# A change to a kernel

A Trainium2 kernel in Tile. Each change is traced through the code before it is run; then its result is given, and at the end why.

## The inputs

From the reference program:

~~~python
D_MODEL = 1024
BATCH = 1
SEQ = 512
DEPTH = 2
HEAD_DIM = 64
A_HEADS = 4
A_CONFIGS = ((128, 1), (512, 4), (2048, 16))
A_ROPE_DIMS = HEAD_DIM // 4
ROPE_THETA = 500000.0
B_Q_HEADS = 8
B_KV_HEADS = 2
B_AXIAL_THETA = 10000.0
C_HEADS = 4
C_ROWS_MAX = 8
C_COLS = 16
GRID_W = 64
Q_BLOCK = 128
D_FF = 4 * D_MODEL
A_WIDTH = A_HEADS * HEAD_DIM
B_Q_WIDTH = B_Q_HEADS * HEAD_DIM
B_KV_WIDTH = B_KV_HEADS * HEAD_DIM
C_WIDTH = C_HEADS * HEAD_DIM
N_BRANCHES = 3
QKV_COLS = 3 * A_WIDTH + B_Q_WIDTH + 2 * B_KV_WIDTH + 3 * C_WIDTH
IN_COLS = QKV_COLS + N_BRANCHES * D_MODEL
DEEPNORM_ALPHA = (2 * DEPTH) ** 0.25
DEEPNORM_BETA = (8 * DEPTH) ** -0.25
LN_EPS = 1e-5
RMS_EPS = 1e-6
NEG_INF = -1e30
kernel_name = "hybrid_dilated_axial_neighbourhood_encoder"
_drawn_inputs = setup_inputs
def setup_inputs(seed: int = 0) -> dict:
    key = jax.random.key(seed)
    ks = jax.random.split(key, 16)
    f32 = jnp.float32
    def normal(k, shape, scale):
        return jax.random.normal(k, shape, f32) * scale
    x = normal(ks[0], (BATCH, SEQ, D_MODEL), 1.0)
    w_in = normal(ks[1], (DEPTH, D_MODEL, IN_COLS), D_MODEL ** -0.5)
    b_gate = normal(ks[2], (DEPTH, N_BRANCHES * D_MODEL), 0.02)
    q_norm_b = 1.0 + normal(ks[3], (DEPTH, HEAD_DIM), 0.02)
    k_norm_b = 1.0 + normal(ks[4], (DEPTH, HEAD_DIM), 0.02)
    rpb_c = normal(ks[5], (DEPTH, C_HEADS, 2 * C_ROWS_MAX - 1, 2 * C_COLS - 1), 0.1)
    w_branch_a = normal(ks[6], (DEPTH, A_WIDTH, D_MODEL), A_WIDTH ** -0.5 * DEEPNORM_BETA)
    w_branch_b = normal(ks[7], (DEPTH, B_Q_WIDTH, D_MODEL), B_Q_WIDTH ** -0.5 * DEEPNORM_BETA)
    w_branch_c = normal(ks[8], (DEPTH, C_WIDTH, D_MODEL), C_WIDTH ** -0.5 * DEEPNORM_BETA)
    w_out = normal(ks[9], (DEPTH, D_MODEL, D_MODEL), D_MODEL ** -0.5 * DEEPNORM_BETA)
    ln1_g = 1.0 + normal(ks[10], (DEPTH, D_MODEL), 0.02)
    ln1_b = normal(ks[11], (DEPTH, D_MODEL), 0.02)
    w_up = normal(ks[12], (DEPTH, D_MODEL, D_FF), D_MODEL ** -0.5)
    w_down = normal(ks[13], (DEPTH, D_FF, D_MODEL), D_FF ** -0.5 * DEEPNORM_BETA)
    ln2_g = 1.0 + normal(ks[14], (DEPTH, D_MODEL), 0.02)
    ln2_b = normal(ks[15], (DEPTH, D_MODEL), 0.02)
    return {"x": x, "w_in": w_in, "b_gate": b_gate, "q_norm_b": q_norm_b,
            "k_norm_b": k_norm_b, "rpb_c": rpb_c, "w_branch_a": w_branch_a,
            "w_branch_b": w_branch_b, "w_branch_c": w_branch_c, "w_out": w_out,
            "ln1_g": ln1_g, "ln1_b": ln1_b, "w_up": w_up, "w_down": w_down,
            "ln2_g": ln2_g, "ln2_b": ln2_b}
def setup_inputs(seed=0):
    import zlib
    import numpy as np
    out = dict(_drawn_inputs(seed))
    spreads = {}
    factors = {'b_gate': 8.0, 'q_norm_b': 8.0, 'k_norm_b': 8.0, 'rpb_c': 8.0, 'w_branch_b': 2.82}
    for name, (base, spread) in spreads.items():
        noise = np.random.default_rng([zlib.crc32(name.encode()), seed]).standard_normal(out[name].shape)
        drawn = base * np.exp(spread * noise) if base else spread * noise
        out[name] = __import__('jax').numpy.asarray(drawn.astype(out[name].dtype))
    for name, factor in factors.items():
        out[name] = (out[name] * factor).astype(out[name].dtype)
    return out
~~~

## The kernel

This version passes the check below. Parts that the changes do not touch are left out, as marked.

~~~python
from collections import deque
from contextlib import ExitStack, nullcontext
import numpy as np
import concourse.bass as bass
import concourse.tile as tile
from concourse import mybir
from concourse._compat import with_exitstack
from concourse.masks import make_identity
F32 = mybir.dt.float32
F32R = mybir.dt.float32r
AF = mybir.ActivationFunctionType
ALU = mybir.AluOpType
AX = mybir.AxisListType
P = 128
L = 2
S = 512
D = 1024
FF = 4096
KB = D // P
TB = S // P
HD = 64
GRID_W = 64
ROWS = S // GRID_W
CC = 16
RAWS = 2
NEG = -1e30
ALPHA = (2 * L) ** 0.25
LN_EPS = 1e-5
RMS_EPS = 1e-6
SCALE = HD ** -0.5
A_CONFIGS = ((128, 1), (512, 4), (2048, 16))
C_KEYS = {0: (0, 2), 1: (0, 3), 2: (1, 4), 3: (2, 4)}
C_OFF = {0: 0, 1: 256, 2: 640, 3: 1024}
C_WID = 1280
LINE = 16
class Split:
    def __init__(self, hi, lo):
        self.hi, self.lo = hi, lo
    def __getitem__(self, i):
        return Split(self.hi[i], self.lo[i])
    def map(self, f):
        return Split(f(self.hi), f(self.lo))
class Work:
    def __init__(self):
        self.queue = deque()
        self.owed = 0.0
    def add(self, *generators):
        self.queue.extend(generators)
    def step(self):
        try:
            return next(self.queue[0])
        except StopIteration:
            self.queue.popleft()
            return 0
    def pump(self, cost):
        self.owed += cost
        while self.queue and self.owed > 0:
            c = self.step()
            if c is None:
                break
            self.owed -= c
        self.owed = min(self.owed, 0.0)
    def finish(self, generator):
        while generator in self.queue:
            if self.step() is None:
                raise RuntimeError("blocked")
    def flush(self):
        while self.queue:
            if self.step() is None:
                raise RuntimeError("blocked")
class Chores:
    def __init__(self):
        self.queue = []
        self.turn = 0
    def add(self, generator):
        self.queue.append([generator, 0])
    def step(self, waits):
        for c in self.queue:
            if waits and c[1] > self.turn:
                continue
            try:
# ... lines 82 to 89 left out
    def pump(self):
        self.turn += 1
        self.step(True)
        if len(self.queue) > 2:
            self.step(True)
    def flush(self):
        while self.queue:
            if not self.step(False):
                raise RuntimeError("blocked")
@with_exitstack
def encoder(ctx: ExitStack, tc: tile.TileContext, x, x_t, w_qkv, w_c, w_gate, b_gate, qn, kn, rpb,
# ... lines 101 to 103 left out
    const = ctx.enter_context(tc.tile_pool(name="const", bufs=1))
    wts = ctx.enter_context(tc.tile_pool(name="wts", bufs=1))
    glob = ctx.enter_context(tc.tile_pool(name="glob", bufs=1))
    dram = ctx.enter_context(tc.tile_pool(name="dram", bufs=1, space=bass.MemoryType.DRAM))
    edge = ctx.enter_context(tc.tile_pool(name="edge", bufs=1, side="right"))
    edge.tile([P, LINE // 2], F32, name="edge")
    psum = ctx.enter_context(tc.tile_pool(name="psum", bufs=8, space=bass.MemoryType.PSUM))
    def bank(name):
        return psum.tile([P, 512], F32, tag="ps", name=name)
    def f32(ap):
        return ap.bitcast(F32)
    ident = const.tile([P, P], F32, name="ident")
    make_identity(nc, ident)
    nhalf = const.tile([P, 16], F32, name="nhalf")
    nc.vector.memset(nhalf, -0.5)
    def mm3(ps, lhs, rhs, start, stop):
        nc.tensor.matmul(ps, lhs.hi, rhs.hi, start=start, stop=False)
        nc.tensor.matmul(ps, lhs.hi, rhs.lo, start=False, stop=False)
        nc.tensor.matmul(ps, lhs.lo, rhs.hi, start=False, stop=stop)
    extra = [None]
    def cuts(i):
        return [slice(0, 512), slice(512, 1024)] if i < 2 else [slice(None)]
    class Stream:
        def __init__(self):
            self.todo, self.issued, self.ready = deque(), deque(), deque()
            self.used = [0, 0]
            self.turn, self.burst = 0, 1
            self.split_count = self.issue_count = 0
        def plan(self, srcs, more=None):
            more = more or [0] * len(srcs)
            self.todo.extend(zip(srcs, more))
        def split(self):
            raw, more, _ = self.issued.popleft()
            pool, n = (extra[0], 3) if more else (wts, 5)
            self.used[more] += 1
            hi = pool.tile([P, 1024], F32R, tag="whi", name="whi", bufs=n)
            lo = pool.tile([P, 1024], F32R, tag="wlo", name="wlo", bufs=n)
            for s in cuts(self.split_count):
                nc.scalar.activation(hi[:, s], raw[:, s], AF.Copy)
                nc.vector.tensor_tensor(lo[:, s], raw[:, s], f32(hi[:, s]), op=ALU.subtract)
            self.split_count += 1
            w = Split(hi, lo)
            w.more = more
            self.ready.append(w)
        def issue(self):
            while self.todo and len(self.issued) < RAWS:
                src, more = self.todo.popleft()
                raw = wts.tile([P, 1024], F32, tag="raw", name="raw", bufs=RAWS)
                for s in cuts(self.issue_count):
                    nc.sync.dma_start(raw[:, s], src[:, s])
                self.issue_count += 1
                self.issued.append((raw, more, self.turn))
        def advance(self):
            self.turn += 1
            n = self.burst
            while n and self.issued and self.issued[0][2] < self.turn:
                more = self.issued[0][1]
                if self.used[more] == (5, 3)[more]:
                    break
                self.split()
                n -= 1
            self.issue()
        def take(self, k):
            if not self.ready:
                self.issue()
                self.split()
            w = self.ready.popleft()
            self.advance()
            v = w.map(lambda t: t.rearrange("p (k n) -> p k n", k=k))
            v.more = w.more
            return v
        def free(self, w):
            self.used[w.more] -= 1
    stream = Stream()
    def split_psum(dst, ps, scale=None):
        if scale is None:
            nc.scalar.activation(dst.hi, ps, AF.Copy)
            nc.vector.tensor_tensor(dst.lo, ps, f32(dst.hi), op=ALU.subtract)
        else:
            nc.scalar.activation(dst.hi, ps, AF.Copy, scale=scale)
            nc.vector.scalar_tensor_tensor(dst.lo, ps, scale, f32(dst.hi), op0=ALU.mult, op1=ALU.subtract)
    xT = Split(glob.tile([P, TB, KB, P], F32R, name="xTh"), glob.tile([P, TB, KB, P], F32R, name="xTl"))
    def transpose_in(tb, row):
        for g in range(2):
            ps = bank("pst")
            for j in range(4):
                k = 4 * g + j
                nc.tensor.transpose(ps[:, j * P:(j + 1) * P], row[:, k * P:(k + 1) * P], ident)
            split_psum(xT[:, tb, 4 * g:4 * g + 4], ps.rearrange("p (a b) -> p a b", a=4))
    def load_x(pool, src):
        xs = []
        for tb in range(TB):
            t = pool.tile([P, D], F32, tag=f"x{tb}", name="x")
            nc.sync.dma_start(t, src[tb * P:(tb + 1) * P, :])
            xs.append(t)
        return xs
    def add_stats(pool, z, ps, n, scale, st):
        s = slice(n * 512, (n + 1) * 512)
        nc.vector.scalar_tensor_tensor(z[:, s], z[:, s], scale, ps, op0=ALU.mult, op1=ALU.add)
        if st is not None:
            nc.vector.bn_stats(st[:, n], z[:, s])
    def layer_norm(pool, z, st, gb, after=None):
        mv = pool.tile([P, LINE], F32, tag="mv", name="mv", bufs=4)[:, :2]
        nc.vector.bn_aggr(mv, st.rearrange("p a b -> p (a b)"))
        ve = pool.tile([P, LINE], F32, tag="ve", name="ve", bufs=4)[:, :2]
        nc.vector.tensor_scalar(ve[:, :1], mv[:, 1:2], LN_EPS, None, op0=ALU.add)
        nc.gpsimd.tensor_tensor(ve[:, 1:], ve[:, :1], nhalf[:, :1], op=ALU.pow)
        nc.vector.scalar_tensor_tensor(z, z, mv[:, 0:1], gb[:, 0], op0=ALU.subtract, op1=ALU.mult)
        for s in (slice(0, 512), slice(512, 1024)):
            nc.vector.scalar_tensor_tensor(z[:, s], z[:, s], ve[:, 1:], gb[:, 1, s], op0=ALU.mult, op1=ALU.add)
            if after:
                after(s)
    def stats_tile(pool):
        return pool.tile([P, LINE], F32, tag="st", name="st", bufs=4)[:, :12].rearrange("p (a b) -> p a b", a=2)
    def load_gb(pool, g, b):
        t = pool.tile([P, 2, D], F32, tag="gb", name="gb", bufs=1)
        for i, v in enumerate((g, b)):
            nc.sync.dma_start(t[:, i], bass.AP(tensor=v.tensor, offset=v.offset, ap=[[0, P], [1, D]]))
        return t
    ropea = const.tile([P, 2, TB, 16], F32, name="ropea")
    ropeb = const.tile([P, 2, TB, HD], F32, name="ropeb")
    def by_columns(t):
        return t.rearrange("p (r q c) -> p q r c", r=ROWS, q=TB, c=CC)
    def blocks(t):
        return t.rearrange("p (q r c) -> p q r c", r=ROWS, q=TB, c=CC)
    def as_is(t):
        return t
    def attention(l, keep, qk, open_heads):
        work = Work()
        V, raws = {}, {}
        flags = set()
        chores = Chores()
        def value_tile():
            return pool.tile([P, TB, 2, 2 * HD], F32R, tag="v", name="v", bufs=3)
        def put_value(v, ps):
            split_psum(Split(v[..., :HD], v[..., HD:]), ps)
        def raw_tile(name, n):
            raws[name] = qk.tile([P, TB, n], F32, tag="rw", name="rw", bufs=1)
        def project(n, evac, cost, before=None, order=None):
            per = 1024 // n
            nw = KB // per
            w, ps = [], {}
            order = order or [(tb, i) for tb in range(TB) for i in range(nw)]
            for tb, i in order:
                if before:
                    before(tb, i)
                while len(w) <= i:
                    w.append(stream.take(per))
                if i == 0:
                    ps[tb] = bank("psq")[:, :n]
                for j in range(per):
                    k = i * per + j
                    mm3(ps[tb], xT[:, tb, k], w[i][:, j], k == 0, k == KB - 1)
                    yield cost
                if i == nw - 1:
                    if tb == TB - 1:
                        for c in w:
                            stream.free(c)
                    evac(tb, ps[tb])
        def a_qk(tb, ps):
            if tb == 0:
                raw_tile("a", 512)
            nc.scalar.activation(raws["a"][:, tb], ps, AF.Copy)
            v = raws["a"][:, tb].rearrange("p (h d) -> p h d", d=HD)
            x1 = v[:, :, 0:16]
            t1 = qk.tile([P, 8, 16], F32, tag="ra1", name="ra1", bufs=1)
            t2 = qk.tile([P, 8, 16], F32, tag="ra2", name="ra2", bufs=1)
            cos = ropea[:, 0, tb][:, None, :].to_broadcast([P, 8, 16])
            s0 = ropea[:, 1, tb, 0:8][:, None, :].to_broadcast([P, 8, 8])
            s1 = ropea[:, 1, tb, 8:16][:, None, :].to_broadcast([P, 8, 8])
            nc.vector.tensor_tensor(t1, x1, cos, op=ALU.mult)
            nc.vector.tensor_tensor(t2[:, :, 0:8], v[:, :, 8:16], s0, op=ALU.mult)
            nc.vector.tensor_tensor(t2[:, :, 8:16], v[:, :, 0:8], s1, op=ALU.mult)
            nc.vector.tensor_tensor(x1, t1, t2, op=ALU.add)
        def a_v(tb, ps):
            if tb == 0:
                V["a"] = [value_tile(), value_tile()]
            for i in range(2):
                put_value(V["a"][i][:, tb], ps[:, i * P:(i + 1) * P].rearrange("p (h d) -> p h d", d=HD))
        def b_kv(tb, ps):
            if tb == 0:
                assert "a1" in flags
                raw_tile("b", 640)
                V["b"] = value_tile()
            nc.scalar.activation(raws["b"][:, tb, 512:], ps[:, :P], AF.Copy)
            put_value(V["b"][:, tb], ps[:, P:].rearrange("p (h d) -> p h d", d=HD))
        def b_q(tb, ps):
            nc.scalar.activation(raws["b"][:, tb, :512], ps, AF.Copy)
            chores.add(norm_rotate(tb))
        def norm_rotate(tb):
            raw = raws["b"][:, tb]
            r = raw.rearrange("p (h d) -> p h d", d=HD)
            sq = pool.tile([P, 10, HD], F32, tag="sq", name="sq", bufs=2)
            nc.scalar.activation(sq, r, AF.Square)
            cs = pool.tile([P, 2, 2, HD], F32, tag="cs", name="cs", bufs=1)
            nc.vector.tensor_tensor(cs, gqk, ropeb[:, :, tb][:, None].to_broadcast([P, 2, 2, HD]), op=ALU.mult)
            yield 1
            ss = pool.tile([P, 2, LINE], F32, tag="ss", name="ss", bufs=2)[:, :, :10]
# ... lines 302 to 306 left out
            t2 = pool.tile([P, 10, HD], F32, tag="sq", name="t2", bufs=2)
            spans = ((0, 8), (8, 10))
            for i, (h0, h1) in enumerate(spans):
                r4, t4 = (t[:, h0:h1].rearrange("p h (a b d) -> p h a b d", a=2, b=2) for t in (r, t2))
                sin = cs[:, i, 1].rearrange("p (a b d) -> p a b d", a=2, b=2)
                for b in range(2):
                    nc.gpsimd.tensor_tensor(t4[:, :, :, b], r4[:, :, :, 1 - b],
                                            sin[:, None, :, b].to_broadcast([P, h1 - h0, 2, 16]), op=ALU.mult)
            yield 2
            for i, (h0, h1) in enumerate(spans):
                nc.vector.tensor_tensor(r[:, h0:h1], r[:, h0:h1],
                                        cs[:, i, 0][:, None, :].to_broadcast([P, h1 - h0, HD]), op=ALU.mult)
            nc.vector.tensor_tensor(r, r, t2, op=ALU.add)
            if tb == TB - 1:
                flags.add("b")
        def wide(out, name):
            w = stream.take(KB)
            ps = bank(name)
            out.append(ps)
            for k in range(KB):
                mm3(ps, w[:, k], xT[:, :, k], k == 0, k == KB - 1)
                yield 1
            stream.free(w)
        c_rows = {}
        def c_project(m):
            got = []
            yield from wide(got, "psc")
            c_rows[m] = keep.tile([P, S], F32, tag="t", name="ct", bufs=2)
            nc.scalar.activation(blocks(c_rows[m]), by_columns(got[0]), AF.Copy)
        def c_values(m):
            while m == 0 and "a" not in flags:
                yield None
            V["c", m] = value_tile()
            ps = bank("psv")
            for tb in range(TB):
                nc.tensor.transpose(ps[:, tb * P:(tb + 1) * P], c_rows[m][:, tb * P:(tb + 1) * P], ident)
            put_value(V["c", m], ps.rearrange("p (t h d) -> p t h d", t=TB, d=HD))
            yield 0.5
        pairs = {}
        def transposed(raw, col):
            ps = bank("psk")
            for tb in range(TB):
                nc.tensor.transpose(ps[:, tb * P:(tb + 1) * P], raw[:, tb, col:col + P], ident)
            return ps
        def head_k(ps, h, src=as_is, dst=as_is):
            k = Split(pool.tile([P, S], F32R, tag="kh", name="kh", bufs=3),
                      pool.tile([P, S], F32R, tag="kl", name="kl", bufs=3))
            own = slice(h * HD, (h + 1) * HD)
            for i in (h, 1 - h):
                to = slice(i * HD, (i + 1) * HD)
                nc.scalar.activation(dst(k.hi[to]), src(ps[own]), AF.Copy)
                nc.vector.tensor_tensor(dst(k.lo[to]), src(ps[own]), dst(f32(k.hi[own])), op=ALU.subtract)
            return k
        def head_q(ps, h, src=as_is, dst=as_is):
            q = pool.tile([P, S], F32R, tag="qs", name="qs", bufs=3)
            own, other = (slice(i * HD, (i + 1) * HD) for i in (h, 1 - h))
            nc.scalar.activation(dst(q[own]), src(ps[own]), AF.Copy, scale=SCALE)
            cut = [slice(None)] if src is as_is else [(slice(None), i) for i in range(TB)]
            for i in cut:
                nc.vector.scalar_tensor_tensor(dst(q[other])[i], src(ps[own])[i], SCALE, dst(f32(q[own]))[i],
                                               op0=ALU.mult, op1=ALU.subtract)
            return q
        def c_pair(m):
            got = []
            yield from wide(got, "psc")
            yield from wide(got, "psc")
            chores.add(prepare("c", m, *got, (by_columns, blocks)))
            yield 1
# ... lines 375 to 390 left out
        def make_pair(name, m):
            kt = None
            if name == "a":
                qt, kt = transposed(raws["a"], m * P), transposed(raws["a"], 256 + m * P)
            else:
                if m == 0:
                    kt = transposed(raws["b"], 512)
                qt = transposed(raws["b"], m * P)
            flags.add(f"{name}{m}")
            return prepare(name, m, qt, kt)
        bias = {}
        def load_bias(h):
            bias[h] = pool.tile([P, C_WID], F32, tag="bias", name="bias", bufs=2)
            nc.sync.dma_start(bias[h], rpb[l, h])
        def keys_of(name, qb):
            return C_KEYS[qb] if name == "c" else (0, TB)
        def scores(name, h, qb):
            ks, qs = pairs[name, h // 2]
            q, k = qs[h % 2], ks[h % 2]
            k0, k1 = keys_of(name, qb)
            n = (k1 - k0) * P
            ps = bank("pss")[:, :n]
            nc.tensor.matmul(ps, q[:, qb * P:(qb + 1) * P], k.hi[:, k0 * P:k1 * P], start=True, stop=False)
            nc.tensor.matmul(ps, q[:, qb * P:(qb + 1) * P], k.lo[:, k0 * P:k1 * P], start=False, stop=True)
            p = pool.tile([P, S], F32, tag="p", name="p", bufs=4)[:, :n]
            st = pool.tile([P, LINE], F32, tag="stat", name="stat", bufs=4)
            if name == "b":
                s = ps
                nc.vector.tensor_reduce(st[:, 0:1], ps, axis=AX.X, op=ALU.max)
            else:
                s = p
                add = maska[:, (3 - qb) * P:(3 - qb) * P + S] if name == "a" else bias[h][:, C_OFF[qb]:C_OFF[qb] + n]
                nc.vector.tensor_tensor_reduce(s, ps, add, 1.0, -3e38, ALU.add, ALU.max, st[:, 0:1])
            nc.vector.tensor_scalar(st[:, 1:2], st[:, 0:1], -1.0, None, op0=ALU.mult)
            nc.scalar.activation(p, s, AF.Exp, bias=st[:, 1:2], accum_out=st[:, 2:3])
            def normalize():
                nc.vector.reciprocal(st[:, 3:4], st[:, 2:3])
                (nc.vector if name == "c" else nc.gpsimd).tensor_scalar(p, p, st[:, 3:4], 1.0, op0=ALU.mult, op1=ALU.mult)
            return p, normalize
        pts = {}
        def turn(name, h, qb, p):
            if qb == 0:
                pts["now"] = Split(pool.tile([P, TB, S], F32R, tag="pth", name="pth", bufs=1),
                                   pool.tile([P, TB, S], F32R, tag="ptl", name="ptl", bufs=1))
            pt = pts["now"]
            k0, k1 = keys_of(name, qb)
            n = k1 - k0
            ps = bank("psp")[:, :n * P]
            for j in range(n):
                nc.tensor.transpose(ps[:, j * P:(j + 1) * P], p[:, j * P:(j + 1) * P], ident)
            split_psum(pt[:, k0:k1, qb * P:(qb + 1) * P], ps.rearrange("p (k q) -> p k q", q=P))
        oT = {}
        def values(name, h):
            v = {"a": lambda: V["a"][h // 2][:, :, h % 2], "b": lambda: V["b"][:, :, h // 4],
                 "c": lambda: V["c", h // 2][:, :, h % 2]}[name]()
            pt = pts["now"]
            po = bank("pso")
            order = (1, 2, 0, 3) if name == "c" else range(TB)
            for i, kb in enumerate(order):
                q0, q1 = keys_of(name, kb)
                sl = slice(q0 * P, q1 * P)
                nc.tensor.matmul(po[:, sl], v[:, kb], pt.hi[:, kb, sl], start=i == 0, stop=False, skip_group_check=True)
                nc.tensor.matmul(po[:, sl], v[:, kb], pt.lo[:, kb, sl], start=False, stop=i == TB - 1, skip_group_check=True)
            half = (h % 2) * HD
            if half == 0:
                oT["part"] = pool.tile([P, S], F32, tag="of", name="of", bufs=1)
            of = oT["part"]
            dst, a, b = of[half:half + HD], po[:HD], po[HD:]
            if name == "c":
                dst = by_columns(dst)
                a, b = blocks(a), blocks(b)
            nc.scalar.activation(dst, a, AF.Copy)
            nc.vector.tensor_tensor(dst, dst, b, op=ALU.add)
            if half:
                m = h // 2
                slot = {"a": (0, 1), "c": (2, 3), "b": (4, 0, 1, 2)}[name][m]
                o = Split(keep.tile([P, S], F32R, tag=f"oh{slot}", name="oh", bufs=1),
                          keep.tile([P, S], F32R, tag=f"ol{slot}", name="ol", bufs=1))
                split_psum(o, of)
                oT[name, m] = o
        merged = [None] * KB
        def gate(br, m, out):
            got = []
            yield from wide(got, "psg")
            j = br * KB + m
            nc.scalar.activation(out, got[0], AF.Tanh, bias=hb[:, j:j + 1], scale=0.5)
        def gates_a(ms):
            for m in ms:
                merged[m] = keep.tile([P, S], F32, tag=f"mg{m}", name="mg", bufs=1)
                yield from gate(0, m, merged[m])
        wbr = {}
        def branch(name, m, t):
            nk = 4 if name == "b" else 2
            per = 8 // nk
            if m % per == 0:
                wbr[name] = stream.take(8)
            w = wbr[name]
            ps = bank("psb")
            for k in range(nk):
                mm3(ps, w[:, (m % per) * nk + k], oT[name, k], k == 0, k == nk - 1)
                yield 1
            if m % per == per - 1:
                stream.free(w)
            nc.vector.scalar_tensor_tensor(t, t, 1.0, ps, op0=ALU.add, op1=ALU.mult)
        def branch_a():
            for m in range(KB):
                yield from branch("a", m, merged[m])
        def gated(name, m):
            t = keep.tile([P, S], F32, tag="t", name="t", bufs=2)
            yield from gate({"b": 1, "c": 2}[name], m, t)
            yield from branch(name, m, t)
            nc.gpsimd.tensor_tensor(merged[m], merged[m], t, op=ALU.add)
        def branch_c():
            for m in range(KB):
                yield from gated("c", m)
        g = lambda br, ms: [w_gate[l, br * KB + m] for m in ms]
        stream.plan(g(0, (0, 1)) + [w_qkv[l, i] for i in (10, 11)])
        stream.plan([w_c[l, i] for i in (0, 2, 4, 1, 3)])
        stream.plan([w_qkv[l, i] for i in (6, 7, 8, 9)] + [w_c[l, 5]])
        stream.plan(g(0, range(2, 8)) + [w_ba[l, 0], w_ba[l, 1]])
        for m in range(KB):
            stream.plan(g(2, [m]) + ([w_bc[l, m // 4]] if m % 4 == 0 else []))
        cp = [c_pair(0), c_pair(1)]
        bq = project(512, b_q, 1)
        def before(tb, i):
            if l == 0:
                if i == 0 and tb < 2:
                    late.popleft()()
                if (tb, i) in ((0, 3), (1, 3)):
                    late.popleft()()
            elif i == 0 and tb in (1, 2):
                late.popleft()()
        order = None
        if l == 0:
            order = [(tb, i) for i in range(4) for tb in range(2)] + [(tb, i) for tb in (2, 3) for i in range(4)]
        work.add(project(512, a_qk, 1, before, order))
        with tc.manual_schedule() if l == 0 else nullcontext():
            work.flush()
        pool = open_heads()
        hb = keep.tile([P, 4 * KB], F32, tag="hb", name="hb")[:, :3 * KB]
        nc.sync.dma_start(hb, b_gate[l])
        nc.vector.tensor_scalar(hb, hb, 0.5, None, op0=ALU.mult)
        gqk = pool.tile([P, 2, 2, HD], F32, tag="gqk", name="gqk", bufs=1)
# ... lines 534 to 537 left out
        maska = pool.tile([P, 3 * P + S], F32, tag="bias", name="maska", bufs=2)
# ... lines 539 to 549 left out
        slots = [(name, h, qb) for name, n in (("a", 4), ("c", 4), ("b", 8)) for h in range(n) for qb in range(TB)]
        rate = {"a": 2.1, "c": 2.85, "b": 1.6}
        def need(key):
            if key[:2] == ("c", 0) or key[:2] == ("c", 2):
                work.finish(cp[key[1] // 2])
            if key == ("b", 0):
                work.finish(bq)
            if key[1] % 2 == 0 and (key[0], key[1] // 2) not in pairs:
                if key == ("b", 0) and "b0" not in flags:
                    chores.flush()
                    chores.add(make_pair("b", 0))
                chores.flush()
        probs = deque()
        def ahead(i):
            if i < len(slots):
                nxt = slots[i]
                if nxt[2] == 0:
                    need(nxt[:2])
                p, normalize = scores(*nxt)
                probs.append(p)
                if nxt[2] == TB - 1:
                    flags.add(nxt[0] + "abcdefgh"[nxt[1]])
                return normalize
            return lambda: None
        ahead(0)()
        ahead(1)()
        for i, (name, h, qb) in enumerate(slots):
            normalize = ahead(i + 2)
            chores.pump()
            work.pump(rate[name])
            normalize()
            if qb == 0 and i:
                values(*slots[i - 1][:2])
                if (name, h) == ("a", 2):
                    flags.add("a")
            turn(name, h, qb, probs.popleft())
            if name == "a" and h == 1 and qb == 0:
                chores.add(make_pair("a", 1))
            if qb == 2 and (name, h) in (("a", 3), ("c", 0), ("c", 1)):
                load_bias(1 if name == "a" else h + 2)
            if "b" in flags and "cc" in flags and "b0" not in flags:
                chores.add(make_pair("b", 0))
            if name == "b" and h % 2 == 1 and h < 7 and qb == 0:
                chores.add(make_pair("b", h // 2 + 1))
            chores.pump()
            work.pump(rate[name])
        work.flush()
        stream.plan([a for m in range(KB) for a in g(1, [m]) + ([w_bb[l, m // 2]] if m % 2 == 0 else [])])
        def tail():
            steps = 0
            for m in range(KB):
                for _ in gated("b", m):
                    steps += 1
                    if steps == 4:
                        values(*slots[-1][:2])
                yield merged[m]
        return tail
    def token_major(lhs, n_k, half_done, done, between=None):
        ps = [[bank("psd") for _ in range(2)] for _ in range(TB)]
        held = []
        def step(k, w, tb, n):
            mm3(ps[tb][n], lhs[k][:, tb * P:(tb + 1) * P], w[:, n], k == 0, k == n_k - 1)
        for k in range(n_k):
            w = stream.take(2)
            if k < n_k - 4:
                for tb in range(TB):
                    for n in range(2):
                        step(k, w, tb, n)
                stream.free(w)
            else:
                held.append((k, w))
        for tb in range(TB):
            for n in range(2):
                for k, w in held:
                    step(k, w, tb, n)
                half_done(tb, n, ps[tb][n])
                if n == 0 and between:
                    between(tb)
            done(tb)
        for k, w in held:
            stream.free(w)
    late = deque()
    x_dram = x
    right = ExitStack()
    xp = right.enter_context(tc.tile_pool(name="x", bufs=1, side="right", reuse_waits="tile"))
    stream.plan([w_qkv[0, i] for i in range(6)])
    def split_x(tb, t, cut):
        for s in cut:
            nc.scalar.activation(xT.hi[:, tb, s], t[:, s], AF.Copy)
            nc.vector.tensor_tensor(xT.lo[:, tb, s], t[:, s], f32(xT.hi[:, tb, s]), op=ALU.subtract)
    for tb in range(TB):
        t = xp.tile([P, KB, P], F32, tag=f"x{tb}", name="xt")
        cut = [slice(0, 4), slice(4, 8)] if tb == 0 else [slice(0, 8)]
        for s in cut:
            nc.sync.dma_start(t[:, s], x_t[tb, :, s])
        late.append(lambda tb=tb, t=t, cut=cut: split_x(tb, t, cut))
        if tb == 0:
            stream.issue()
    nc.sync.dma_start(ropea, rope_a)
    for l in range(L):
        with ExitStack() as left:
            def pool(stack, name, side="left"):
                return stack.enter_context(tc.tile_pool(name=f"{name}{l}", bufs=1, side=side, reuse_waits="tile"))
            keep = pool(left, "keep")
            with ExitStack() as inner:
                def open_heads():
                    right.close()
                    return pool(inner, "heads")
                tail = attention(l, keep, pool(inner, "qk"), open_heads)()
                sums = [next(tail)]
            xp = pool(right, "x", "right")
            extra[0] = pool(right, "wts", "right")
            stream.plan([w_out[l, k] for k in range(KB)], [0] * 4 + [1] * 3 + [0])
            for half in range(2):
                more = [int(m % 8 in (1, 4, 6)) for m in range(16)]
                stream.plan([w_up[l, half * 16 + m] for m in range(16)], more)
                stream.plan([w_down[l, half * 16 + m] for m in range(16)], more[:12] + [1] * 3 + [0])
            if l < L - 1:
                stream.plan([w_qkv[l + 1, i] for i in range(6)])
            with ExitStack() as inner:
                mix = pool(inner, "mix", "right")
                gb = load_gb(mix, ln1_g[l], ln1_b[l])
                xs = load_x(xp, x_dram)
                mg = []
                for m in range(KB):
                    if m:
                        sums.append(next(tail))
                    t = Split(mix.tile([P, S], F32R, tag=f"mh{m}", name="mh"),
                              mix.tile([P, S], F32R, tag=f"ml{m}", name="ml"))
                    split_psum(t, sums[m], scale=0.5)
                    mg.append(t)
                left.close()
                st = [stats_tile(mix) for _ in range(TB)]
                def half_done(tb, n, ps):
                    add_stats(mix, xs[tb], ps, n, ALPHA, st[tb])
                def done(tb):
                    layer_norm(mix, xs[tb], st[tb], gb)
                    late.append(lambda: transpose_in(tb, xs[tb]))
                def between(tb):
                    if tb > 1:
                        late.popleft()()
                stream.burst = 2
                token_major(mg, KB, half_done, done, between)
                stream.burst = 1
            mlp = pool(left, "mlp")
            gb = load_gb(mlp, ln2_g[l], ln2_b[l])
            if l < L - 1:
                x_dram = dram.tile([S, D], F32, name="x_dram")
            for half in range(2):
                hid = []
                def hidden(m, ps):
                    r = mlp.tile([P, S], F32, tag="r", name="r", bufs=2)
                    nc.scalar.activation(r, ps, AF.Relu)
                    nc.vector.tensor_tensor(r, r, r, op=ALU.mult)
                    t = Split(mlp.tile([P, S], F32R, tag=f"hh{m}", name="hh"),
                              mlp.tile([P, S], F32R, tag=f"hl{m}", name="hl"))
                    split_psum(t, r)
                    hid.append(t)
# ... lines 708 to 723 left out
                def half_done(tb, n, ps):
                    add_stats(mlp, xs[tb], ps, n, 1.0 if half else ALPHA, st[tb] if half else None)
                def done(tb):
                    if not half:
                        return
                    z = xs[tb]
                    dst = (out if l == L - 1 else x_dram)[tb * P:(tb + 1) * P, :]
                    layer_norm(mlp, z, st[tb], gb, lambda s: nc.sync.dma_start(dst[:, s], z[:, s]))
                    if l < L - 1:
                        late.append(lambda: transpose_in(tb, z))
                def between(tb):
                    if half and l < L - 1 and tb > 1:
                        late.popleft()()
# ... lines 737 to 740 left out
def _tables():
# ... lines 742 to 747 left out
    mask_a = np.where(count > 0, np.log(np.maximum(count, 1)), NEG).astype(np.float32)
    def angles(p, half, theta):
        inv = np.float32(theta) ** (-np.arange(half, dtype=np.float32) / np.float32(half))
        return (p.astype(np.float32)[:, None] * inv.astype(np.float32)[None, :]).astype(np.float32)
    def table(*angs):
        cos = np.concatenate([np.concatenate([np.cos(a)] * 2, -1) for a in angs], -1)
        sin = np.concatenate([np.concatenate([-np.sin(a), np.sin(a)], -1) for a in angs], -1)
        t = np.stack([cos, sin]).astype(np.float32)
        return np.ascontiguousarray(t.reshape(2, TB, P, -1).transpose(2, 0, 1, 3))
# ... lines 757 to 765 left out
    for qb in range(TB):
        k0, k1 = C_KEYS[qb]
        ck, rk = cq[k0:k1].reshape(-1), rq[k0:k1].reshape(-1)
        ok = (ck[None] >= c0[qb][:, None]) & (ck[None] < c0[qb][:, None] + CC)
        at = (rk[None] - rq[qb][:, None] + 7) * 31 + np.clip(ck[None] - cq[qb][:, None] + 15, 0, 30)
        idx.append(np.where(ok, at, 15 * 31))
    return mask_a, rope_a, rope_b, np.concatenate(idx, -1)
def _by_features(w, n):
    k, m = w.shape
    return w.reshape(k // P, P, m // n, n).transpose(2, 1, 0, 3).reshape(m // n, P, -1)
def _by_rows(w, n):
    k = w.shape[0]
    per = 1024 // n
    return w.reshape(k // P // per, per, P, n).transpose(0, 2, 1, 3).reshape(-1, P, 1024)
def _swap(g):
    return np.stack([g, g.reshape(-1, 2, 2, 16)[:, :, ::-1].reshape(g.shape)], 1)
def kernel(x, w_in, b_gate, q_norm_b, k_norm_b, rpb_c, w_branch_a, w_branch_b, w_branch_c, w_out,
# ... lines 783 to 791 left out
    def branch(w):
        k = w.shape[0]
        m = 8 // (k // P)
        return w.reshape(k // P, P, 8 // m, m, P).transpose(2, 1, 3, 0, 4).reshape(-1, P, 1024)
# ... lines 796 to 817 left out
    args = [nc.dram_tensor(k, v.shape, mybir.dt.from_np(v.dtype), kind="ExternalInput").ap() for k, v in arrays.items()]
    args.append(nc.dram_tensor("out", (S, D), F32, kind="ExternalOutput").ap())
# ... lines 820 to 824 left out
~~~

## The check

Each version is built for the chip and then run in the instruction-level simulator with its race detector on. The run must end, and the outputs must be finite and agree with the reference within bounds. A version can fail by a data race, a semaphore race, a deadlock, NaN or inf, wrong values, a read of memory that it has not written, or a refusal by the build. The simulator fills memory that was never written with NaN and refuses most reads of bytes that still belong to an earlier tile. Tile gives a tile its slot at its first write; tiles of one tag take their slots in the order in which the code first writes them, while other ready work may be reordered; a deadlock over slots is found when the kernel is built.

## Change 1, to the kernel above

~~~diff
--- before.py
+++ after.py
@@ -23,6 +23,9 @@
 ROWS = S // GRID_W
 CC = 16
 RAWS = 2
+AHEAD = 4
+FIRST = [1, 1, 0, 0, 0, 0]
+SQ = 32
 NEG = -1e30
 ALPHA = (2 * L) ** 0.25
 LN_EPS = 1e-5
@@ -134,10 +137,10 @@
             self.todo.extend(zip(srcs, more))
         def split(self):
             raw, more, _ = self.issued.popleft()
-            pool, n = (extra[0], 3) if more else (wts, 5)
+            pool = extra[0] if more else wts
             self.used[more] += 1
-            hi = pool.tile([P, 1024], F32R, tag="whi", name="whi", bufs=n)
-            lo = pool.tile([P, 1024], F32R, tag="wlo", name="wlo", bufs=n)
+            hi = pool.tile([P, 1024], F32R, tag="whi", name="whi", bufs=AHEAD)
+            lo = pool.tile([P, 1024], F32R, tag="wlo", name="wlo", bufs=AHEAD)
             for s in cuts(self.split_count):
                 nc.scalar.activation(hi[:, s], raw[:, s], AF.Copy)
                 nc.vector.tensor_tensor(lo[:, s], raw[:, s], f32(hi[:, s]), op=ALU.subtract)
@@ -158,7 +161,7 @@
             n = self.burst
             while n and self.issued and self.issued[0][2] < self.turn:
                 more = self.issued[0][1]
-                if self.used[more] == (5, 3)[more]:
+                if self.used[more] == AHEAD:
                     break
                 self.split()
                 n -= 1
@@ -255,10 +258,9 @@
                     k = i * per + j
                     mm3(ps[tb], xT[:, tb, k], w[i][:, j], k == 0, k == KB - 1)
                     yield cost
+                if tb == TB - 1:
+                    stream.free(w[i])
                 if i == nw - 1:
-                    if tb == TB - 1:
-                        for c in w:
-                            stream.free(c)
                     evac(tb, ps[tb])
         def a_qk(tb, ps):
             if tb == 0:
@@ -334,7 +336,7 @@
             c_rows[m] = keep.tile([P, S], F32, tag="t", name="ct", bufs=2)
             nc.scalar.activation(blocks(c_rows[m]), by_columns(got[0]), AF.Copy)
         def c_values(m):
-            while m == 0 and "a" not in flags:
+            while m == 0 and "a" not in flags or m == 1 and ("a", 1) not in oT:
                 yield None
             V["c", m] = value_tile()
             ps = bank("psv")
@@ -416,51 +418,74 @@
             st = pool.tile([P, LINE], F32, tag="stat", name="stat", bufs=4)
             if name == "b":
                 s = ps
-                nc.vector.tensor_reduce(st[:, 0:1], ps, axis=AX.X, op=ALU.max)
+                nc.vector.tensor_reduce(st[:, 1:2], ps, axis=AX.X, op=ALU.max, negate=True)
+                sign = 1.0
             else:
                 s = p
                 add = maska[:, (3 - qb) * P:(3 - qb) * P + S] if name == "a" else bias[h][:, C_OFF[qb]:C_OFF[qb] + n]
-                nc.vector.tensor_tensor_reduce(s, ps, add, 1.0, -3e38, ALU.add, ALU.max, st[:, 0:1])
-            nc.vector.tensor_scalar(st[:, 1:2], st[:, 0:1], -1.0, None, op0=ALU.mult)
-            nc.scalar.activation(p, s, AF.Exp, bias=st[:, 1:2], accum_out=st[:, 2:3])
+                nc.vector.tensor_tensor_reduce(s, ps, add, -1.0, 3e38, ALU.add, ALU.min, st[:, 1:2])
+                sign = -1.0
+            nc.scalar.activation(p, s, AF.Exp, bias=st[:, 1:2], scale=sign, accum_out=st[:, 2:3])
             def normalize():
                 nc.vector.reciprocal(st[:, 3:4], st[:, 2:3])
-                (nc.vector if name == "c" else nc.gpsimd).tensor_scalar(p, p, st[:, 3:4], 1.0, op0=ALU.mult, op1=ALU.mult)
+                nc.gpsimd.tensor_scalar(p, p, st[:, 3:4], 1.0, op0=ALU.mult, op1=ALU.mult)
             return p, normalize
         pts = {}
         def turn(name, h, qb, p):
             if qb == 0:
-                pts["now"] = Split(pool.tile([P, TB, S], F32R, tag="pth", name="pth", bufs=1),
-                                   pool.tile([P, TB, S], F32R, tag="ptl", name="ptl", bufs=1))
-            pt = pts["now"]
+                pts["at"] = pts.get("at", 0) ^ 1
+                pts["sq"] = pool.tile([P, TB * 4, TB, SQ], F32, tag=f"tx{pts['at']}", name="tx", bufs=1)
+                for kb in range(TB):
+                    q0, q1 = keys_of(name, kb)
+                    for a, b in ((0, q0), (q1, TB)):
+                        if a < b:
+                            nc.gpsimd.memset(pts["sq"][:, 4 * kb:4 * kb + 4, a:b], 0.0)
             k0, k1 = keys_of(name, qb)
-            n = k1 - k0
-            ps = bank("psp")[:, :n * P]
-            for j in range(n):
-                nc.tensor.transpose(ps[:, j * P:(j + 1) * P], p[:, j * P:(j + 1) * P], ident)
-            split_psum(pt[:, k0:k1, qb * P:(qb + 1) * P], ps.rearrange("p (k q) -> p k q", q=P))
+            nc.vector.transpose(pts["sq"][:, 4 * k0:4 * k1, qb], p.rearrange("p (c a) -> p c a", a=SQ))
+        def gather(name, h, queues):
+            lo = pool.tile([P, TB, S], F32R, tag="ptl", name="ptl", bufs=1)
+            pts["lo"], pts["of"] = lo, pts["at"]
+            for n in range(16):
+                i, j = n % 4, n // 4
+                dst = f32(lo)[j * SQ:(j + 1) * SQ].rearrange("a k (i r) -> a k i r", i=4)[:, :, i]
+                src = pts["sq"][i * SQ:(i + 1) * SQ].rearrange("a (k j) q b -> a k j (q b)", j=4)[:, :, j]
+                queues[n % len(queues)].dma_start(dst, src)
+        def by_squares(t, q0, q1):
+            return t.rearrange("p (i q b) -> p i q b", i=4, q=TB)[:, :, q0:q1]
+        def settle(name, kbs):
+            if kbs[0] == 0:
+                pts["hi"] = pool.tile([P, TB, S], F32R, tag=f"tx{pts['of']}", name="pth", bufs=1)
+            for kb in kbs:
+                q = keys_of(name, kb)
+                hi, lo = (by_squares(pts[n][:, kb], *q) for n in ("hi", "lo"))
+                nc.scalar.activation(hi, f32(lo), AF.Copy)
+                (nc.vector, nc.gpsimd)[kb % 2].tensor_tensor(lo, f32(lo), f32(hi), op=ALU.subtract)
         oT = {}
         def values(name, h):
             v = {"a": lambda: V["a"][h // 2][:, :, h % 2], "b": lambda: V["b"][:, :, h // 4],
                  "c": lambda: V["c", h // 2][:, :, h % 2]}[name]()
-            pt = pts["now"]
             po = bank("pso")
             order = (1, 2, 0, 3) if name == "c" else range(TB)
             for i, kb in enumerate(order):
                 q0, q1 = keys_of(name, kb)
-                sl = slice(q0 * P, q1 * P)
-                nc.tensor.matmul(po[:, sl], v[:, kb], pt.hi[:, kb, sl], start=i == 0, stop=False, skip_group_check=True)
-                nc.tensor.matmul(po[:, sl], v[:, kb], pt.lo[:, kb, sl], start=False, stop=i == TB - 1, skip_group_check=True)
+                to = by_squares(po, q0, q1)
+                for n in ("hi", "lo"):
+                    nc.tensor.matmul(to, v[:, kb], by_squares(pts[n][:, kb], q0, q1), start=(i, n) == (0, "hi"),
+                                     stop=(i, n) == (TB - 1, "lo"), skip_group_check=True)
             half = (h % 2) * HD
             if half == 0:
                 oT["part"] = pool.tile([P, S], F32, tag="of", name="of", bufs=1)
             of = oT["part"]
             dst, a, b = of[half:half + HD], po[:HD], po[HD:]
             if name == "c":
-                dst = by_columns(dst)
-                a, b = blocks(a), blocks(b)
-            nc.scalar.activation(dst, a, AF.Copy)
-            nc.vector.tensor_tensor(dst, dst, b, op=ALU.add)
+                to = dst.rearrange("p (i r q c) -> p i r q c", i=4, r=2, q=TB)
+                cut = [(lambda t, r=r: t.rearrange("p (i q r c) -> p i r q c", i=4, q=TB, r=2)[:, :, r], to[:, :, r])
+                       for r in range(2)]
+            else:
+                cut = [(lambda t: by_squares(t, 0, TB), dst.rearrange("p (q i b) -> p i q b", q=TB, i=4))]
+            for f, to in cut:
+                nc.scalar.activation(to, f(a), AF.Copy)
+                nc.vector.tensor_tensor(to, to, f(b), op=ALU.add)
             if half:
                 m = h // 2
                 slot = {"a": (0, 1), "c": (2, 3), "b": (4, 0, 1, 2)}[name][m]
@@ -495,12 +520,18 @@
         def branch_a():
             for m in range(KB):
                 yield from branch("a", m, merged[m])
-        def gated(name, m):
+        def half_gate(name, m):
             t = keep.tile([P, S], F32, tag="t", name="t", bufs=2)
             yield from gate({"b": 1, "c": 2}[name], m, t)
+            return t
+        def gated(name, m, t=None):
+            if t is None:
+                t = yield from half_gate(name, m)
             yield from branch(name, m, t)
             nc.gpsimd.tensor_tensor(merged[m], merged[m], t, op=ALU.add)
         def branch_c():
+            while ("c", 1) not in oT:
+                yield None
             for m in range(KB):
                 yield from gated("c", m)
         g = lambda br, ms: [w_gate[l, br * KB + m] for m in ms]
@@ -578,11 +609,17 @@
             chores.pump()
             work.pump(rate[name])
             normalize()
-            if qb == 0 and i:
-                values(*slots[i - 1][:2])
-                if (name, h) == ("a", 2):
-                    flags.add("a")
             turn(name, h, qb, probs.popleft())
+            if i >= TB:
+                before = slots[i - TB][:2]
+                if qb in (1, 2):
+                    settle(before[0], ((0, 1), (2, 3))[qb - 1])
+                if qb == TB - 1:
+                    values(*before)
+                    if before == ("a", 1):
+                        flags.add("a")
+            if qb == TB - 1:
+                gather(name, h, (nc.sync,) if i < len(slots) - 1 else (nc.sync, nc.scalar))
             if name == "a" and h == 1 and qb == 0:
                 chores.add(make_pair("a", 1))
             if qb == 2 and (name, h) in (("a", 3), ("c", 0), ("c", 1)):
@@ -594,14 +631,25 @@
             chores.pump()
             work.pump(rate[name])
         work.flush()
-        stream.plan([a for m in range(KB) for a in g(1, [m]) + ([w_bb[l, m // 2]] if m % 2 == 0 else [])])
+        stream.plan(g(1, (0, 1)) + [w_bb[l, 0]])
+        stream.plan([a for m in range(2, KB) for a in g(1, [m]) + ([w_bb[l, m // 2]] if m % 2 else [])])
+        def drain(gen):
+            while True:
+                try:
+                    next(gen)
+                except StopIteration as e:
+                    return e.value
         def tail():
-            steps = 0
+            last = slots[-1][:2]
+            settle(last[0], (0, 1))
+            ts = [drain(half_gate("b", 0))]
+            settle(last[0], (2, 3))
+            ts.append(drain(half_gate("b", 1)))
+            values(*last)
             for m in range(KB):
-                for _ in gated("b", m):
-                    steps += 1
-                    if steps == 4:
-                        values(*slots[-1][:2])
+                drain(gated("b", m, ts[m]))
+                if m + 2 < KB:
+                    ts.append(drain(half_gate("b", m + 2)))
                 yield merged[m]
         return tail
     def token_major(lhs, n_k, half_done, done, between=None):
@@ -632,7 +680,8 @@
     x_dram = x
     right = ExitStack()
     xp = right.enter_context(tc.tile_pool(name="x", bufs=1, side="right", reuse_waits="tile"))
-    stream.plan([w_qkv[0, i] for i in range(6)])
+    extra[0] = right.enter_context(tc.tile_pool(name="early", bufs=1, side="right", reuse_waits="tile"))
+    stream.plan([w_qkv[0, i] for i in range(6)], FIRST)
     def split_x(tb, t, cut):
         for s in cut:
             nc.scalar.activation(xT.hi[:, tb, s], t[:, s], AF.Copy)
@@ -659,13 +708,12 @@
                 sums = [next(tail)]
             xp = pool(right, "x", "right")
             extra[0] = pool(right, "wts", "right")
-            stream.plan([w_out[l, k] for k in range(KB)], [0] * 4 + [1] * 3 + [0])
+            stream.plan([w_out[l, k] for k in range(KB)], [0, 1] * 4)
             for half in range(2):
-                more = [int(m % 8 in (1, 4, 6)) for m in range(16)]
-                stream.plan([w_up[l, half * 16 + m] for m in range(16)], more)
-                stream.plan([w_down[l, half * 16 + m] for m in range(16)], more[:12] + [1] * 3 + [0])
+                stream.plan([w_up[l, half * 16 + m] for m in range(16)], [0, 1] * 8)
+                stream.plan([w_down[l, half * 16 + m] for m in range(16)], [0, 1] * 8)
             if l < L - 1:
-                stream.plan([w_qkv[l + 1, i] for i in range(6)])
+                stream.plan([w_qkv[l + 1, i] for i in range(6)], FIRST)
             with ExitStack() as inner:
                 mix = pool(inner, "mix", "right")
                 gb = load_gb(mix, ln1_g[l], ln1_b[l])
~~~

### Trace

1. Hunks in order.
- Constants `AHEAD = 4`, `FIRST`, `SQ = 32`.
- `split`, `advance`: tags `whi`/`wlo` get 4 slots in both `wts` and `extra[0]`; limit 4.
- `project`: each weight is freed after its last token block.
- `c_values(1)` blocks until `oT["a", 1]` exists.
- `scores`: the negated maximum goes straight to `st[:, 1:2]`; Exp gets `scale=sign`; normalising is always on GpSimd.
- `turn`: VectorE 32×32 transposes into `pts["sq"]` [128, 16, 4, 32] F32, tags `tx0`/`tx1`; GpSimd memsets; bank `psp` is removed.
- `gather`: 16 SBUF-to-SBUF DMAs into `f32(lo)`, tag `ptl`.
- `settle`: `hi` on tag `tx{of}`; `lo` is overwritten in place.
- `values`: strided PSUM output in `pso`, new evacuation views.
- `half_gate`, `branch_c`, the slot loop and `tail`: new order; tag `t` has 2 slots.
- Pool `early`; new `more` lists.

2. Softmax. For a and c, `s = -(ps + add)` if the scale of -1.0 multiplies the sum, and the accumulator is min(s) = -max. Exp computes `-s + min(s)` = score - max. For b, the bias is -max with `sign = 1.0`. The Trainium skill does not say where `tensor_tensor_reduce` applies its scale, so this line is plausible but unproven.

3. Layout. The Trainium skill, "VectorE: DVE Perf Modes", states that the transpose works on independent 32×32 blocks. With query partition 32i+b and key column 32c+a, `sq[32i+a, c, qb, b] = p[32i+b, 32c+a]`. In `gather`, c = 4k+j, so `lo[32j+a, k, (i, q, b)]` holds key 128k+32j+a against query 128q+32i+b. Trip n=0 is i=0, j=0; n=6 is i=2, j=1; n=15 is i=3, j=3. The 16 destinations are disjoint and cover `lo`, in runs of 512 bytes. The `po` columns are (i, q, b), and the a/b evacuation maps them to `(q i b)`, which is token order.

For c, block position r·16+c equals 32i+b, so r = 2i+r2 and b = 16·r2+c. The token is r·64+q·16+c = i·128+r2·64+q·16+c, which is exactly `(i r q c)` on `dst`.

4. Is every byte of `sq` written before `gather`? For c, kb=0 is written by qb 0,1 (`C_KEYS` 0 and 1 contain 0) and the memset covers q 2..3. kb=1: qb 0,1,2, memset q 3. kb=2: qb 1,2,3, memset q 0. kb=3: qb 2,3, memset q 0..1. Coverage is complete. For a and b both ranges are empty and the transposes fill everything.

5. Accumulation in `values("c")`. The order is 1, 2, 0, 3. The kb=1 `hi` matmul starts the group, clears the bits of the bank and sets q 0..2 only. kb=2 adds on q 1,2 and overwrites q 3, where the bit is clear; its `lo` matmul adds. The Trainium skill, "PSUM — Partial Sum Buffer", states that a strided output sets bits only on addressed columns. The output spans 128 partitions, so all four quadrants are cleared, and the sums are right.

6. Slots `tx`. Head 0: `sq` on `tx1`, gather at slot 3, `of = 1`. Slot 4: `sq` of head 1 on `tx0`. Slot 5: `hi` of head 0 on `tx1`, after the gather reads. Slot 7: `values` of head 0 reads `hi` and `lo`, and is traced before `gather` takes the single `ptl` slot. Slot 8: `sq` of head 2 on `tx1`, after those matmuls. Both shapes are 8 KiB per partition. No cycle forms, down to `tail`, where `values(*last)` follows both `settle` calls.

7. Tag `t` in `tail`. `ts[0]` and `ts[1]` take both slots; `gated("b", 0)` ends the reads of `ts[0]` before `half_gate("b", 2)` writes. Weight takes: g0, g1, bb0, g2, then m=1 reuses bb0, g3, bb1, g4, g5, bb2, g6, g7, bb3. The plan gives g0, g1, bb0, g2, g3, bb1, g4, g5, bb2, g6, g7, bb3, which matches. `oT["b", 3]` exists before `branch("b", 0)`.

8. Weight slots. The first projection holds 4 weights: 2 in `early`, 2 in `wts`. `bq` holds 4 in `wts`, all four slots; `advance` stops at 4, and `w[0]` is freed at tb=3 before a later take forces a split. `token_major` holds the last four, `more` = 0,1,0,1, two per pool. Splits with `more=1` could precede `extra[0] = pool(right, "wts", "right")` only if planned earlier, and `w_out` is planned after that line. Both `FIRST` entries are consumed before `right.close()`.

9. Delayed `values`. The V of a heads 0,1 is last read at slot 11, where flag "a" is set; heads 2,3 at slot 19, guarded by `("a", 1) not in oT`. Can `work.finish(cp[0])`, reached at i=14, or `work.finish(cp[1])` at i=22, meet a blocked generator? Slot 11 precedes 14 and slot 19 precedes 22. The `work.add` order is in lines left out, as are `prepare` and `step`.

10. Space. The `tx` pair plus `ptl` is 24 KiB against 16 KiB before, +8 KiB; `wts` drops 2 × 4 KiB, -8 KiB; `extra` grows by 8 KiB. The MLP phase is unchanged (wts -8, extra +8). `early` adds 32 KiB only before the heads pool opens, the same size as `extra` in that phase of layer 1. The total cannot be formed.

11. Operand legality of `ptl`. `lo` is declared F32R. The Trainium skill, "DMA: Bandwidth & Descriptors", states that a float32r destination always casts, and that casting is GpSimd only. The `f32(lo)` view avoids that, so the sync queue sees a plain F32 copy with partitions in dim 0 on both sides. In the passing code every F32R tile that feeds a matmul is written only by compute instructions with an F32R output. Here a DMA writes F32 bytes into a tile that `values` reads as F32R. `settle` overwrites every byte read, with an F32R output, before the matmul: `lo = f32(lo) - f32(hi)`. Whether the build looks at all writers of the tile or only the last is not stated. The same holds for slot `tx`, although `hi` is a new tile. New also: GpSimd writing an F32R output for odd kb, with three free dims, in place; `nc.vector.transpose` with a strided 3-D output; `negate=True`; matmul outputs with three free dims. No printed line proves any illegal.

12. Neighbours. On GpSimd, normalise, memset and the `settle` subtraction touch different tiles, and all operands are SBUF. On VectorE, the transpose has one input, and the `settle` inputs both start at partition 0. Removing `psp` removes only its own bank waits; Tile orders normalise, transpose, DMA and `settle` through the tiles.

13. Weighing. Layout, coverage, accumulation bits, slots and weight order all close on printed lines, and no certain fault appears. The possible ones, in order met: a build refusal over the F32 write into F32R `ptl` or a new operand form, then a block in hidden work order, then the scale semantics of step 2. The riskiest access is the DMA into `f32(lo)`. The version is expected to pass.

Verdict before the run: it passes the check (chance of passing: 57 in 100).

### Result

The version passed the check.

## Why change 1 passed

A near version read memory that it had not written, or went out of bounds:

~~~text
RuntimeError: Attempt to read data for sbuf tensor tx_1184 (id: 158) accessed memory that's potentially conflicting with
  - pth_1057 (line 452, id: 141)
~~~

From that version to this one:

~~~diff
--- before.py
+++ after.py
@@ -436,4 +436,9 @@
                 pts["at"] = pts.get("at", 0) ^ 1
                 pts["sq"] = pool.tile([P, TB * 4, TB, SQ], F32, tag=f"tx{pts['at']}", name="tx", bufs=1)
+                for kb in range(TB):
+                    q0, q1 = keys_of(name, kb)
+                    for a, b in ((0, q0), (q1, TB)):
+                        if a < b:
+                            nc.gpsimd.memset(pts["sq"][:, 4 * kb:4 * kb + 4, a:b], 0.0)
             k0, k1 = keys_of(name, qb)
             nc.vector.transpose(pts["sq"][:, 4 * k0:4 * k1, qb], p.rearrange("p (c a) -> p c a", a=SQ))
~~~

The most fragile place is the DMA in `gather`. Its source `pts["sq"][i * SQ:(i + 1) * SQ].rearrange("a (k j) q b -> a k j (q b)", j=4)[:, :, j]` reads all 4 key blocks by all 4 query blocks. For a c head, `turn` transposes only `4 * k0:4 * k1` per `qb`, and `C_KEYS` gives 2 + 3 + 3 + 2 = 10 of the 16 block pairs. The `nc.gpsimd.memset` loop writes the other six: kb 0 at q 2..3, kb 1 at q 3, kb 2 at q 0, kb 3 at q 0..1.

The near version lacks that loop. Its `sq` tile `tx_1184` shares tag `tx{...}` with `hi`, so the six gaps still belonged to `pth_1057`, the `hi` tile that held the slot earlier. The message names both tiles but not the reader; that is likely a `gather` DMA of the first c head. The rule comes from the check: most reads of bytes that still belong to an earlier tile are refused.

`settle` and `values` restrict themselves to `keys_of(name, kb)` through `by_squares`, so the zeros never reach a matmul. On a chip the omission would likely copy stale bytes that nothing uses (not run).

The trace in hindsight. Step 4 decided the case: its coverage list (which counts to 10 transposed pairs and 6 memset pairs) is complete only with the memset loop, which the near version lacks. The pass settles, for the build and simulator only, the doubts of step 2 (where the scale of `tensor_tensor_reduce` applies) and step 11 (the DMA into `f32(lo)`, the GpSimd F32R output, `negate=True`, the strided transpose and matmul outputs). Steps 8 and 9 rested on the left-out `work.add` order, `prepare` and `step`; step 10 formed no total. The pass shows no block and no shortage of space. Step 13 ranked the F32R write as riskiest, while the near version failed on coverage.

To carry over. When a change replaces range-limited reads with a DMA that copies a whole tile, list for each head type which blocks are written under that tile's own name before the copy. Gaps in a slot shared by tag still belong to the earlier tile, even if no later instruction uses them.
